# A change to a kernel

A Trainium2 kernel in raw Bass. Each change is traced through the code before it is run; then its result is given, and at the end why.

## The inputs

From the reference program:

~~~python
D_MODEL = 2048
BATCH = 1
SEQ = 256
DEPTH = 2
N_A = (DEPTH + 1) // 2
N_B = DEPTH - N_A
D_RNN = D_MODEL
LRU_BLOCK = 256
N_BLK = D_RNN // LRU_BLOCK
CONV_W = 4
LRU_C = 8.0
N_HEADS = D_MODEL // 128
NOPE_D = 128
ROPE_D = 64
QK_D = NOPE_D + ROPE_D
V_D = 128
Q_LORA = 512
KV_LORA = 512
ROPE_THETA = 10000.0
Q_BLOCK = 128
D_FF = ((8 * D_MODEL // 3 + 255) // 256) * 256
NORM_EPS = 1e-6
kernel_name = "yoco_rglru_mla_hybrid"
_drawn_inputs = setup_inputs
def setup_inputs(seed: int = 0) -> dict:
    key = jax.random.key(seed)
    ks = jax.random.split(key, 32)
    f32 = jnp.float32
    def w(k, shape, fan_in):
        return jax.random.normal(k, shape, f32) * (fan_in ** -0.5)
    def gain(k, shape):
        return 1.0 + 0.02 * jax.random.normal(k, shape, f32)
    def bias(k, shape):
        return 0.02 * jax.random.normal(k, shape, f32)
    x = jax.random.normal(ks[0], (BATCH, SEQ, D_MODEL), f32)
    offset = jax.random.randint(ks[1], (BATCH, 1), 0, 1024, dtype=jnp.int32)
    positions = offset + jnp.arange(SEQ, dtype=jnp.int32)[None, :]
    u = jax.random.uniform(ks[2], (N_A, D_RNN), f32, minval=0.9, maxval=0.999)
    a0 = u ** (1.0 / LRU_C)
    lru_lambda = jnp.log(a0) - jnp.log1p(-a0)
    return {
        "x": x,
        "positions": positions,
        "norm_mix": gain(ks[3], (DEPTH, D_MODEL)),
        "norm_ffn": gain(ks[4], (DEPTH, D_MODEL)),
        "lru_w_in": w(ks[5], (N_A, D_MODEL, 2 * D_RNN), D_MODEL),
        "lru_b_in": bias(ks[6], (N_A, 2 * D_RNN)),
        "lru_conv_w": w(ks[7], (N_A, CONV_W, D_RNN), CONV_W),
        "lru_conv_b": bias(ks[8], (N_A, D_RNN)),
        "lru_w_gate": w(ks[9], (N_A, N_BLK, LRU_BLOCK, 2 * LRU_BLOCK), LRU_BLOCK),
        "lru_b_gate": bias(ks[10], (N_A, N_BLK, 2 * LRU_BLOCK)),
        "lru_lambda": lru_lambda,
        "lru_w_out": w(ks[11], (N_A, D_RNN, D_MODEL), D_RNN),
        "lru_b_out": bias(ks[12], (N_A, D_MODEL)),
        "kv_norm_in": gain(ks[13], (D_MODEL,)),
        "w_dkv": w(ks[14], (D_MODEL, KV_LORA + ROPE_D), D_MODEL),
        "kv_latent_norm": gain(ks[15], (KV_LORA,)),
        "w_ukv": w(ks[16], (KV_LORA, N_HEADS, NOPE_D + V_D), KV_LORA),
        "k_norm": gain(ks[17], (QK_D,)),
        "w_dq": w(ks[18], (N_B, D_MODEL, Q_LORA), D_MODEL),
        "q_latent_norm": gain(ks[19], (N_B, Q_LORA)),
        "w_uq": w(ks[20], (N_B, Q_LORA, N_HEADS, QK_D), Q_LORA),
        "q_norm": gain(ks[21], (N_B, QK_D)),
        "w_o": w(ks[22], (N_B, N_HEADS * V_D, D_MODEL), N_HEADS * V_D),
        "ffn_w_in": w(ks[23], (DEPTH, D_MODEL, 2 * D_FF), D_MODEL),
        "ffn_w_out": w(ks[24], (DEPTH, D_FF, D_MODEL), D_FF),
    }
def setup_inputs(seed=0):
    import zlib
    import numpy as np
    out = dict(_drawn_inputs(seed))
    spreads = {}
    factors = {'norm_mix': 4.633,
     'norm_ffn': 2.833,
     'lru_b_gate': 8.0,
     'kv_norm_in': 8.0,
     'kv_latent_norm': 8.0,
     'k_norm': 8.0,
     'q_latent_norm': 8.0,
     'q_norm': 8.0,
     'lru_b_out': 2.974}
    for name, (base, spread) in spreads.items():
        noise = np.random.default_rng([zlib.crc32(name.encode()), seed]).standard_normal(out[name].shape)
        drawn = base * np.exp(spread * noise) if base else spread * noise
        out[name] = __import__('jax').numpy.asarray(drawn.astype(out[name].dtype))
    for name, factor in factors.items():
        out[name] = (out[name] * factor).astype(out[name].dtype)
    return out
~~~

## The kernel

This version passes the check below. Parts that the changes do not touch are left out, as marked.

~~~python
from contextlib import ExitStack
import numpy as np
import concourse.bass as bass
from concourse import mybir
F32 = mybir.dt.float32
F32R = mybir.dt.float32r
I32 = mybir.dt.int32
ALU = mybir.AluOpType
ACT = mybir.ActivationFunctionType
AX = mybir.AxisListType
P = 128
SEQ = 256
NT = SEQ // P
D = 2048
KT = D // P
FF = 5632
W = 512
KC = 4
FB = FF // W
NB = D // W
HEADS, NOPE, ROPE, QK, VD = 16, 128, 64, 192, 128
PAIRS = HEADS // 2
KV_LORA = Q_LORA = 512
DKV = KV_LORA + ROPE
HALF = DKV // 2
LT = KV_LORA // P
EPS = 1e-6
SCALE = 1.0 / float(np.sqrt(QK))
NEG = -1e30
C_REC = 0
C_GATE = C_REC + 16
C_GEL = C_GATE + 4
C_LOUT = C_GEL + 16
C_UP0 = C_LOUT + 16
C_DOWN0 = C_UP0 + 8 * FB
C_DKV = C_DOWN0 + 4 * FB
C_DQ = C_DKV + 8
C_PAIR = C_DQ + 4
C_WO = C_PAIR + 2 * PAIRS
C_UP1 = C_WO + 16
C_DOWN1 = C_UP1 + 8 * FB
CHUNKS = C_DOWN1 + 4 * FB
DOWN_C = (C_LOUT, C_DOWN0, C_WO, C_DOWN1)
DOWN_G = (4, FB, 4, FB)
DOWN_G0 = (0, 4, 4 + FB, 8 + FB)
HI0 = {"x": 0, "lru": 16, 0: 80, 1: 96, "mix": 112, 2: 128}
LO0 = {"x": 0, 0: 16, 1: 32, "mix": 48, 2: 64}
G_MIX0, G_FFN0, G_KV, G_MIX1, G_FFN1, G_CKV, G_CQ, G_KN, G_QN = 0, 16, 32, 48, 64, 80, 84, 88, 89
ROWS_A = 90
B_IN, CONV_W, CONV_B = 0, 32, 96
ROWS_B = 112
B_GATE, LAM = 0, 32
ROWS_C = 48
def act_slot(g):
    return 4 * g if g < 2 else 8 + 4 * (g % 2)
TWO_PI = (6.28125, float(np.floor((2 * np.pi - 6.28125) * 2 ** 20) / 2 ** 20))
TWO_PI += (float(2 * np.pi - sum(TWO_PI)),)
PI_DOWN = 3.1415925
def build_program(nc, a, out):
    x, positions = a["x"], a["positions"]
    ctx = ExitStack()
    with ctx:
        def sb(name, shape, dt=F32, stack=ctx):
            return stack.enter_context(nc.sbuf_tensor(name, shape, dt))
        def sem(name):
            return ctx.enter_context(nc.semaphore(name))
        h = sb("h", [P, NT, D])
        act_hi = sb("act_hi", [P, KT, SEQ], F32R)
        act_lo = sb("act_lo", [P, KT, SEQ], F32R)
        raw = sb("raw", [P, 4, KC, W])
        w_hi = sb("w_hi", [P, 4, KC, W], F32R)
        w_lo = sb("w_lo", [P, 4, KC, W], F32R)
        gtmp = sb("gtmp", [P, NT, W])
        utmp = sb("utmp", [P, 4, 260])
        ident = sb("ident", [P, P])
        mask = sb("mask", [P, 3 * P])
        cols = sb("cols", [P, 3, P])
        decay = sb("decay", [P, 2, KT])
        stats = sb("stats", [P, 80])
        minus_half = sb("minus_half", [P, 8])
        rope_c = sb("rope_c", [P, 2, NT, ROPE])
        rope_s = sb("rope_s", [P, 2, NT, ROPE])
        with nc.sbuf_tensor("feat", [P, 4 * FB, SEQ], F32) as feat:
            pass
        with ExitStack() as over:
            sb("feat_0_27", [P, 28, SEQ], F32, over)
            rec_split = sb("rec_split", [P, 4, 2, 2, SEQ], F32R, over)
        with ExitStack() as over:
            sb("feat_0_15", [P, 16, SEQ], F32, over)
            v_sb = sb("v_sb", [P, 2, NT, 2, VD], F32, over)
            kn = sb("kn", [P, NT, 2, NOPE], F32, over)
            kr = sb("kr", [P, NT, 2, ROPE], F32, over)
            qn = sb("qn", [P, NT, 2, QK], F32, over)
            qr = sb("qr", [P, NT, 2, ROPE], F32, over)
            rot = sb("rot", [P, NT, 2, ROPE], F32, over)
            kr_all = sb("kr_all", [P, NT, ROPE], F32, over)
            rot_k = sb("rot_k", [P, NT, ROPE], F32, over)
            knT = sb("knT", [P, 2, SEQ], F32, over)
            qnT = sb("qnT", [P, 2, SEQ], F32, over)
            krT = sb("krT", [P, SEQ], F32, over)
            qrT = sb("qrT", [P, 2, SEQ], F32, over)
            pT = sb("pT", [P, 2, 3 * P], F32, over)
        with ExitStack() as over:
            sb("feat_0_19", [P, 20, SEQ], F32, over)
            bout = sb("bout", [P, D], F32, over)
# ... lines 106 to 114 left out
        xn = flat[:, 0:NT * D].rearrange("p (t d) -> p t d", t=NT)
        ckr = flat[:, 0:NT * DKV].rearrange("p (t d) -> p t d", t=NT)
        cq = flat[:, 5 * SEQ:5 * SEQ + NT * Q_LORA].rearrange("p (t d) -> p t d", t=NT)
        gi = gtmp[:, :, :].rearrange("p t w -> p (t w)").rearrange("p (a b) -> p a b", a=4)
        probs = utmp[:, :, :].rearrange("p a b -> p (a b)")[:, 0:2 * 3 * P].rearrange("p (e k) -> p e k", e=2)
        sq = gtmp[:, :, :].rearrange("p t w -> p (t w)")[:, 0:NT * 2 * QK].rearrange("p (t e d) -> p t e d", t=NT, e=2)
        junk = utmp[:, :, :].rearrange("p a b -> p (a b)")[:, 0:2 * W].rearrange("p (t w) -> p t w", t=NT)
        ps = [ctx.enter_context(nc.psum_tensor(f"bank{i}", [P, W], F32)) for i in range(8)]
        SS_X, SS_D, SS_T, RS = 0, 2, 10, 12
        SS_C, RS_C, SS_Q, RS_Q, SS_KR = 20, 22, 24, 26, 28
        SS_K, RS_K, SS_QH, RS_QH = 30, 34, 38, 42
        MX, NMX, PSUMS, RPS = 46, 50, 54, 58
# ... lines 127 to 131 left out
        raw_in = [sem(f"raw_in{s}") for s in range(4)]
        w_hi_done = sem("w_hi_done")
        w_lo_done = sem("w_lo_done")
        chunk_used = sem("chunk_used")
        consts = sem("consts")
        cols_mm = sem("cols_mm")
# ... lines 138 to 218 left out
            yield rows[0:16, 0, :], a["norm_mix"][0].rearrange("(r c) -> r c", c=P)
            yield rows[16:32, 0, :], a["norm_ffn"][0].rearrange("(r c) -> r c", c=P)
            yield rows[32:48, 0, :], a["kv_norm_in"].rearrange("(r c) -> r c", c=P)
            yield rows[48:64, 0, :], a["norm_mix"][1].rearrange("(r c) -> r c", c=P)
            yield rows[64:80, 0, :], a["norm_ffn"][1].rearrange("(r c) -> r c", c=P)
            yield rows[80:84, 0, :], a["kv_latent_norm"].rearrange("(r c) -> r c", c=P)
            yield rows[84:88, 0, :], a["q_latent_norm"][0].rearrange("(r c) -> r c", c=P)
            yield rows[88:89, 0, :], a["k_norm"][0:NOPE].rearrange("(r c) -> r c", c=P)
            yield rows[89:90, 0, :], a["q_norm"][0, 0:NOPE].rearrange("(r c) -> r c", c=P)
            yield rows[0:32, 1, :], a["lru_b_in"][0].rearrange("(r c) -> r c", c=P)
            yield rows[32:96, 1, :], a["lru_conv_w"][0].rearrange("w (r c) -> (w r) c", c=P)
            yield rows[96:112, 1, :], a["lru_conv_b"][0].rearrange("(r c) -> r c", c=P)
            yield rows[0:32, 2, :], a["lru_b_gate"][0].rearrange("n (r c) -> (n r) c", c=P)
            yield rows[32:48, 2, :], a["lru_lambda"][0].rearrange("(r c) -> r c", c=P)
        def rope_loads():
            yield posi[:, :], positions[0].rearrange("(t p) -> p t", p=P)
            yield invf[:, :], a["inv_freq"][0:1, :].broadcast_to([P, 32])
            yield rope_g[:, 0, :], a["k_norm"][NOPE:QK].rearrange("(o d) -> o d", o=1).broadcast_to([P, ROPE])
            yield rope_g[:, 1, :], a["q_norm"][0:1, NOPE:QK].broadcast_to([P, ROPE])
        vec_loads, rope_in_loads = list(vector_loads()), list(rope_loads())
        VEC_ALL, ROPE_ALL = 16 * len(vec_loads), 16 * len(rope_in_loads)
        @block.sync
        def _(sp_):
            for t in range(NT):
                sp_.dma_start(h[:, t, :], x[0, t * P:(t + 1) * P, :]).then_inc(x_in[t], 16)
            def load(m, s, src, dst=None):
                if not (isinstance(m, int) and m == 0):
                    sp_.wait_ge(w_lo_done, 4 * m + s - 3)
                sp_.dma_start(raw[:, s, :, :] if dst is None else dst, src).then_inc(raw_in[s], 16)
            def tile_rows(w, r, c, width=W):
                return w[r:r + KC * P, :].rearrange("(k p) n -> p k n", p=P)[:, :, bass.ds(c, width)]
            w_in = a["lru_w_in"][0]
            for dst, src in vec_loads[:6]:
                sp_.dma_start(dst, src, allow_slow_non_contiguous=True).then_inc(vec_in, 16)
            for s in range(4):
                if s == 1:
                    sp_.wait_ge(vec_in, VEC_ALL)
                load(0, s, tile_rows(w_in, s * KC * P, D))
            with sp_.Fori(1, NB) as j:
                for s in range(4):
                    load(j + C_REC // 4, s, tile_rows(w_in, s * KC * P, j * W + D))
            gate_rows = a["lru_w_gate"][0].rearrange("n d e -> (n d) e")
            for s in range(4):
                load(C_GATE // 4, s, tile_rows(gate_rows, s * KC * P, 0))
            with sp_.Fori(0, NB) as j:
                for s in range(4):
                    load(j + C_GEL // 4, s, tile_rows(w_in, s * KC * P, j * W))
            def down(w, c0, groups):
                by_group = w.rearrange("(g k p) n -> p g k n", k=KC, p=P)
                with sp_.Fori(0, groups) as g:
                    for b in range(NB):
                        src = by_group[:, bass.ds(g, 1), :, b * W:(b + 1) * W]
                        load(g + c0 // 4, b, src.rearrange("p g k n -> p (g k) n"))
            def up(w, c0):
                with sp_.Fori(0, FB) as i:
                    for c in range(8):
                        col = i * W + (c // 4) * FF
                        load(2 * i + (c0 // 4 + c // 4), c % 4, tile_rows(w, (c % 4) * KC * P, col))
            down(a["lru_w_out"][0], C_LOUT, 4)
            up(a["ffn_w_in"][0], C_UP0)
            down(a["ffn_w_out"][0], C_DOWN0, FB)
            for j in range(8):
                src = a["w_dkv"][2 * j * P:(2 * j + 2) * P, :].rearrange("(k p) n -> p k n", p=P)
                dst = raw[:, j % 4, :, :].rearrange("p k n -> p (k n)")[:, 0:2 * DKV]
                load((C_DKV + j) // 4, j % 4, src, dst.rearrange("p (k n) -> p k n", k=2))
            for s in range(4):
                load(C_DQ // 4, s, tile_rows(a["w_dq"][0], s * KC * P, 0))
            w_ukv = a["w_ukv"].rearrange("c h d -> c (h d)")
            w_uq = a["w_uq"][0].rearrange("c h d -> c (h d)")
            with sp_.Fori(0, PAIRS // 2) as i:
                for u in range(2):
                    load(i + C_PAIR // 4, 2 * u, tile_rows(w_ukv, 0, i * (2 * W) + u * W))
                    dst = raw[:, 2 * u + 1, :, :].rearrange("p k n -> p (k n)")[:, 0:KC * 2 * QK]
                    load(i + C_PAIR // 4, 2 * u + 1, tile_rows(w_uq, 0, i * (4 * QK) + u * 2 * QK, 2 * QK),
                         dst.rearrange("p (k n) -> p k n", k=KC))
            down(a["w_o"][0], C_WO, 4)
            up(a["ffn_w_in"][1], C_UP1)
            down(a["ffn_w_out"][1], C_DOWN1, FB)
            out_v = out[0].rearrange("(t p) d -> p t d", p=P)
            for b in range(NB):
                sp_.wait_ge(h_done, 3 * NB + b + 1)
                sp_.dma_start(out_v[:, :, b * W:(b + 1) * W], h[:, :, b * W:(b + 1) * W]).then_inc(stored, 16)
            sp_.wait_ge(stored, 16 * NB)
        def col(row_tile, c):
            return cols[:, row_tile, c:c + 1]
        def stat(c, n=1):
            return stats[:, c:c + n]
        gain = {"x": G_MIX0, 0: G_FFN0, 1: G_KV, "mix": G_MIX1, 2: G_FFN1}
        def hT_psum(b, q):
            return ps[2 * b + q // 2][:, (q % 2) * SEQ:(q % 2 + 1) * SEQ]
        def lru_bank(idx, q):
            return ps[4 * (idx % 2) + q][:, 0:SEQ]
        def latent_psum(i, q):
            return ps[6 - 2 * i + q // 2][:, (q % 2) * SEQ:(q % 2 + 1) * SEQ]
        def kv_psum(t):
            return ps[t][:, :].rearrange("p (e d) -> p e d", e=2)
        def q_psum(t):
            return ps[2 + t][:, 0:2 * QK].rearrange("p (e d) -> p e d", e=2)
        def seen(t):
            return slice(0, P) if t == 0 else slice(P, 3 * P)
        def score_psum(e, t):
            return ps[4 + e][:, seen(t)]
        def prob(e, t):
            return probs[:, e, seen(t)]
        def mask_of(t):
            return mask[:, 0:P] if t == 0 else mask[:, P:3 * P]
        def gate_block_done(eng, n):
            if n % 2:
                eng.wait_ge(chunk_used, C_GATE + n // 2 + 1)
            else:
                eng.wait_ge(gate_half, n // 2 + 1)
        def source_ready(eng, d, g):
            if d == 0:
                eng.wait_ge(y_done, g + 1)
            elif d == 2:
                eng.wait_ge(o_done, 2 * g + 2)
            else:
                f0 = FB * (d // 2)
                eng.wait_ge(gT_act, g + (f0 + 1))
                eng.wait_ge(gT_dve, g + (f0 + 1))
        def chunk_size(n):
            return 2 * DKV if C_DKV <= n < C_DQ else KC * W
        def flat_chunk(buf, s, size):
            return buf[:, s, :, :].rearrange("p k n -> p (k n)")[:, 0:size]
        @block.scalar
        def _(act):
            A = nc.scalar
            def split(m, s):
                if isinstance(m, int) and 4 * m + s >= CHUNKS:
                    return
                size = chunk_size(4 * m + s) if isinstance(m, int) else KC * W
                act.wait_ge(raw_in[s], 16 * m + 16)
                if not (isinstance(m, int) and m == 0):
                    act.wait_ge(chunk_used, 4 * m + s - 3)
                A.activation(flat_chunk(w_hi, s, size), flat_chunk(raw, s, size), ACT.Copy).then_inc(w_hi_done, 1)
            def act_tiles(kind, b):
                if kind != "x":
                    act.wait_ge(hT_mm, kind * NB + b + 1)
                for q in range(4):
                    k = 4 * b + q
                    if kind == "x" and q % 2 == 0:
                        act.wait_ge(xT_mm, k // 2 + 1)
                    A.activation(act_hi[:, k, :], hT_psum(b, q), ACT.Copy,
                                 scale=col(0, gain[kind] + k)).then_inc(act_hi_done, 1)
                    if kind == 1 and q % 2:
                        A.activation(feat[:, k - 1:k + 1, :].rearrange("p a b -> p (a b)"), ps[2 * b + q // 2][:, :],
                                     ACT.Copy).then_inc(hT_copied, 1)
            def squares(d, b):
                act.wait_ge(h_done, d * NB + b + 1)
                if d + b:
                    act.wait_ge(h_sq, d * NB + b)
                for t in range(NT):
                    i = A.activation(junk[:, t, :], h[:, t, b * W:(b + 1) * W], ACT.Square,
                                     accum_out=stat(SS_D + NB * t + b))
                i.then_inc(h_sq, 1)
            def stationary(d, g, slot):
                source_ready(act, d, g)
                if not isinstance(g, int) or g >= 4:
                    act.wait_ge(chunk_used, 4 * g + (DOWN_C[d] - 4))
                elif d == 2:
                    act.wait_ge(chunk_used, DOWN_C[d] - (g == 0))
                else:
                    act.wait_ge(chunk_used, DOWN_C[d] - 3 + g)
                A.activation(act_hi[:, slot:slot + 4, :], feat[:, bass.ds(4 * g, 4), :], ACT.Copy).then_inc(st_hi, 1)
            def gT_out(i, n):
                act.wait_ge(gT_mm, n)
                A.activation(feat[:, bass.ds(4 * i, 2), :], ps[4][:, :].rearrange("p (a b) -> p a b", a=2),
                             ACT.Copy).then_inc(gT_act, 1)
            def down(d):
                def group(g, slot_next, last=False):
                    for b in range(NB):
                        if b == 0 and isinstance(g, int) and g == 0 and d in (1, 3):
                            gT_out(FB - 1, FB * (d // 2) + FB)
                        if b == 0 and not last:
                            stationary(d, g + 1, slot_next)
                        if last and d < 3:
                            squares(d, b)
                            if b >= 1:
                                act_tiles(d, b - 1)
                        split(g + (DOWN_C[d] // 4 + 1), b)
                if DOWN_G[d] > 4:
                    group(0, act_slot(1))
                    group(1, act_slot(2))
                    with act.Fori(0, (DOWN_G[d] - 3) // 2) as i:
                        for u in range(2):
                            group(2 * i + (2 + u), act_slot(3 + u))
                else:
                    for g in range(DOWN_G[d] - 1):
                        group(g, act_slot(g + 1))
                group(DOWN_G[d] - 1, None, last=True)
            def up(f, c0, d):
                def body(i, first):
                    for c in range(8):
# ... lines 412 to 415 left out
                        if c == 3:
                            act.wait_ge(chunk_used, 8 * i + (c0 + 4))
                            if first:
                                act.wait_ge(rstd_done, d + 1)
# ... lines 420 to 422 left out
                            k.then_inc(silu_done, 1)
                        split(2 * i + ((c0 + c + 4) // 4), c % 4)
                        if c == 5 and isinstance(i, int) and i == FB - 1:
                            stationary(d + 1, 0, act_slot(0))
                body(0, True)
# ... lines 428 to 430 left out
            for dst, src in vec_loads[6:]:
                act.dma_start(dst, src, allow_slow_non_contiguous=True).then_inc(vec_in, 16)
            act.wait_ge(x_rstd, 1)
            A.activation(xn[:, 0, :], h[:, 0, :], ACT.Copy, scale=stat(RS)).then_inc(xn_done, 1)
            act.wait_ge(cols_done, 3)
            act_tiles("x", 0)
# ... lines 437 to 443 left out
            def rec_hi_block(n):
                act.wait_ge(conv_done, n // 2 + 1)
                if n == 0:
                    act.wait_ge(rope_done, 1)
                    act.wait_ge(decay_done, 1)
                if n >= 4:
                    gate_block_done(act, n - 4)
                A.activation(rec_split[:, n % 4, 0, :, :], feat[:, 2 * n:2 * n + 2, :], ACT.Copy).then_inc(rec_hi, 1)
            for n in range(C_REC, C_GATE):
                j = n // 4
# ... lines 454 to 461 left out
                if n % 4 == 3:
                    act.wait_ge(chunk_used, n + 1)
                    if j:
                        act.wait_ge(conv_done, j)
# ... lines 466 to 484 left out
            def decay_tiles(k0):
                act.wait_ge(act_hi_done, HI0["lru"] + 16 + 2 * k0 + 8)
                if k0 == 0:
                    act.wait_ge(decay_done, 1)
                    act.wait_ge(chunk_used, C_GEL)
                if k0 >= 8:
                    act.wait_ge(scan_done, k0 - 4)
# ... lines 492 to 501 left out
            def sqrt_batch(bt):
                act.wait_ge(z_done, 2 * (bt + 1))
                s8 = feat[:, 16 + 8 * bt:24 + 8 * bt, :]
                A.activation(s8, s8, ACT.Sqrt).then_inc(sqrt_done, 1)
            for s in range(16):
                n = C_GEL + s
                if s % 4 == 3:
                    j = s // 4
                    act.wait_ge(chunk_used, n + 1)
                    if j:
                        act.wait_ge(y_done, j)
# ... lines 513 to 527 left out
            for j in range(8):
                if j == 0:
                    act_tiles(1, 3)
                    act.wait_ge(hT_copied, 8)
                    act.wait_ge(act_lo_done, LO0[1] + 16)
                act.wait_ge(chunk_used, C_DKV + j + 1)
                for k in (2 * j, 2 * j + 1):
                    A.activation(act_hi[:, k, :], feat[:, k, :], ACT.Copy,
                                 scale=col(0, G_MIX1 + k)).then_inc(act_hi_done, 1)
                if j == 7:
# ... lines 538 to 549 left out
                    i.then_inc(c_sq, 1)
                split((C_DKV + j + 4) // 4, j % 4)
            def latent_hi(i, g0):
                act.wait_ge(cT_mm, i + 1)
                for q in range(LT):
                    A.activation(act_hi[:, 4 * i + q, :], latent_psum(i, q), ACT.Copy,
                                 scale=col(0, g0 + q)).then_inc(c_hi, 1)
            for j in range(4):
                if j == 2:
                    latent_hi(0, G_CKV)
                if j == 3:
                    act.wait_ge(chunk_used, C_DQ + 4)
                    act.wait_ge(c_sq, 1)
                    for t in range(NT):
                        if t:
                            act.wait_ge(cq_done, 1)
                        A.activation(junk[:, t, :], ps[4 + t][:, :], ACT.Square, scale=stat(RS + 4 + t),
                                     accum_out=stat(SS_Q + t)).then_inc(cq_sq, 1)
                split((C_DQ + j + 4) // 4, j)
            def pair(m, u, live=True, mid=True, old=True, first=False, last=False):
                p = 2 * m + u
                def values():
                    act.wait_ge(k_norm, p + 1)
                    for t in range(NT):
                        i = A.activation(v_sb[:, u, t, :, :], kv_psum(t)[:, :, NOPE:NOPE + VD], ACT.Copy)
                    i.then_inc(v_done, 1)
                if old:
                    for e in range(2):
                        act.wait_ge(s_max, 2 * p - 3 + e)
                        for t in range(NT):
                            sl = prob(e, t)
                            i = A.activation(sl, sl, ACT.Exp, bias=stat(NMX + 2 * e + t),
                                             accum_out=stat(PSUMS + 2 * e + t))
                    i.then_inc(s_exp, 1)
                if first:
                    latent_hi(1, G_CQ)
                if live:
                    act.wait_ge(chunk_used, 2 * p + (C_PAIR + 1))
                    if not first:
                        act.wait_ge(q_ss, p)
                    for t in range(NT):
                        i = A.activation(sq[:, t, :, 0:NOPE], kv_psum(t)[:, :, 0:NOPE], ACT.Square)
                    i.then_inc(k_sq, 1)
                if mid:
                    act.wait_ge(t_mm, p)
                    A.activation(knT[:, :, :].rearrange("p e s -> p (e s)"), ps[4][:, :], ACT.Copy, scale=col(0, G_KN))
                    A.activation(qnT[:, :, :].rearrange("p e s -> p (e s)"), ps[5][:, :], ACT.Copy,
                                 scale=col(0, G_QN)).then_inc(t_act, 1)
                if live:
                    split(m + (C_PAIR // 4 + 1), 2 * u)
                if old:
                    act.wait_ge(pt_mm, p - 1)
                    A.activation(pT[:, 0, :], ps[7][:, 0:3 * P], ACT.Copy).then_inc(pt_act, 1)
                if first:
                    values()
                if live:
                    act.wait_ge(chunk_used, 2 * p + (C_PAIR + 2))
                    act.wait_ge(k_ss, p + 1)
                    for t in range(NT):
                        i = A.activation(sq[:, t, :, :], q_psum(t), ACT.Square)
                    i.then_inc(q_sq, 1)
                if old:
                    act.wait_ge(o_mm, p - 1)
                    A.activation(feat[:, bass.ds(2 * p - 4, 2), :], ps[7][:, :].rearrange("p (e s) -> p e s", e=2),
                                 ACT.Copy).then_inc(o_done, 1)
                if live:
                    if not first:
                        values()
                    if last:
                        stationary(2, 0, act_slot(0))
                    split(m + (C_PAIR // 4 + 1), 2 * u + 1)
            pair(0, 0, mid=False, old=False, first=True)
            pair(0, 1, old=False)
            with act.Fori(1, PAIRS // 2 - 1) as m:
                pair(m, 0)
                pair(m, 1)
            pair(PAIRS // 2 - 1, 0)
            pair(PAIRS // 2 - 1, 1, last=True)
            pair(PAIRS // 2, 0, live=False)
            pair(PAIRS // 2, 1, live=False, mid=False)
            down(2)
            up(1, C_UP1, 2)
            down(3)
        @block.vector
        def _(dve):
            V = nc.vector
            def split(m, s):
                if isinstance(m, int) and 4 * m + s >= CHUNKS:
                    return
                size = chunk_size(4 * m + s) if isinstance(m, int) else KC * W
                dve.wait_ge(w_hi_done, 4 * m + s + 1)
                V.tensor_tensor(flat_chunk(w_lo, s, size), flat_chunk(raw, s, size),
                                flat_chunk(w_hi, s, size).bitcast(F32), ALU.subtract).then_inc(w_lo_done, 1)
            def lo_tile(k, src, g):
                return V.scalar_tensor_tensor(out=act_lo[:, k, :], in0=src, scalar=g,
                                              in1=act_hi[:, k, :].bitcast(F32), op0=ALU.mult, op1=ALU.subtract)
            def act_tiles(kind, b):
                for q in range(4):
                    k = 4 * b + q
                    if q % 2 == 0:
                        dve.wait_ge(act_hi_done, HI0[kind] + k + 2)
                        if kind == 1:
                            dve.wait_ge(hT_copied, k // 2 + 1)
                    lo_tile(k, hT_psum(b, q), col(0, gain[kind] + k)).then_inc(act_lo_done, 1)
            def update(d, b):
                dve.wait_ge(chunk_used, DOWN_C[d] + 4 * (DOWN_G[d] - 1) + b + 1)
                if d == 0 and b == 0:
                    dve.wait_ge(bout_added, 1)
                for t in range(NT):
                    hb = h[:, t, b * W:(b + 1) * W]
                    i = V.tensor_tensor(hb, hb, ps[2 * b + t][:, :], ALU.add)
                i.then_inc(h_done, 1)
            def stationary(g, slot, n):
                dve.wait_ge(st_hi, n)
                V.tensor_tensor(act_lo[:, slot:slot + 4, :], feat[:, bass.ds(4 * g, 4), :],
                                act_hi[:, slot:slot + 4, :].bitcast(F32), ALU.subtract).then_inc(st_lo, 1)
            def gT_out(i, n):
                dve.wait_ge(gT_mm, n)
                V.tensor_copy(feat[:, bass.ds(4 * i + 2, 2), :],
                              ps[5][:, :].rearrange("p (a b) -> p a b", a=2)).then_inc(gT_dve, 1)
            def down(d):
                def group(g, slot_next, last=False):
                    for b in range(NB):
                        if b == 0 and isinstance(g, int) and g == 0 and d in (1, 3):
                            gT_out(FB - 1, FB * (d // 2) + FB)
                        if b == 0 and not last:
                            stationary(g + 1, slot_next, g + (DOWN_G0[d] + 2))
                        if last:
                            update(d, b)
                            if d < 3 and b >= 1:
                                act_tiles(d, b - 1)
                        split(g + (DOWN_C[d] // 4 + 1), b)
                if DOWN_G[d] > 4:
                    group(0, act_slot(1))
                    group(1, act_slot(2))
                    with dve.Fori(0, (DOWN_G[d] - 3) // 2) as i:
                        for u in range(2):
                            group(2 * i + (2 + u), act_slot(3 + u))
                else:
                    for g in range(DOWN_G[d] - 1):
                        group(g, act_slot(g + 1))
                group(DOWN_G[d] - 1, None, last=True)
                if d < 3:
                    dve.wait_ge(h_sq, NB * (d + 1))
# ... lines 694 to 697 left out
            def up(f, c0, d):
                def body(i, first):
                    for c in range(8):
# ... lines 701 to 704 left out
                        if c == 7:
                            dve.wait_ge(chunk_used, 8 * i + (c0 + 8))
                            dve.wait_ge(silu_done, i + (FB * f + 1))
                            for t in range(NT):
# ... lines 709 to 720 left out
            def step(ins):
                n_prep[0] += 1
                ins.then_inc(prep, 1)
                dve.wait_ge(prep, n_prep[0])
# ... lines 725 to 728 left out
            def reduce_angle(dst, tmp, shift, quarter):
                r, n = ang[:, dst, :, :], ang[:, tmp, :, :]
                step(V.tensor_scalar(r, ang[:, 0, :, :], float(1 / (2 * np.pi)), shift, ALU.mult, ALU.add))
                step(V.tensor_scalar(n, r, 12582912.0, None, ALU.add))
                step(V.tensor_scalar(n, n, -12582912.0, None, ALU.add))
                step(V.scalar_tensor_tensor(out=r, in0=n, scalar=-TWO_PI[0], in1=ang[:, 0, :, :],
                                            op0=ALU.mult, op1=ALU.add))
                for part in TWO_PI[1:]:
                    step(V.scalar_tensor_tensor(out=r, in0=n, scalar=-part, in1=r, op0=ALU.mult, op1=ALU.add))
                step(V.tensor_scalar(r, r, quarter, PI_DOWN, ALU.add, ALU.min))
                step(V.tensor_scalar(r, r, -PI_DOWN, None, ALU.max))
# ... lines 740 to 752 left out
            def rec_lo_block(n):
                dve.wait_ge(rec_hi, n + 1)
                V.tensor_tensor(rec_split[:, n % 4, 1, :, :], feat[:, 2 * n:2 * n + 2, :],
                                rec_split[:, n % 4, 0, :, :].bitcast(F32), ALU.subtract).then_inc(rec_lo, 1)
# ... lines 757 to 812 left out
            def gain_of_input(hb):
                t4 = feat[:, 16 + 4 * hb:20 + 4 * hb, :]
                dve.wait_ge(tanh_done, 4 * hb + 4)
                V.scalar_tensor_tensor(out=t4, in0=feat[:, 40:44, :], scalar=1.0, in1=t4, op0=ALU.add,
                                       op1=ALU.mult).then_inc(z_step, 1)
                dve.wait_ge(z_step, hb + 1)
                V.tensor_scalar(t4, t4, 1e-34, None, ALU.max).then_inc(z_done, 1)
            def scans(bt):
                dve.wait_ge(sqrt_done, bt + 1)
                dve.wait_ge(ix_done, 4 * (bt + 1))
                s8 = feat[:, 16 + 8 * bt:24 + 8 * bt, :]
                V.tensor_tensor(s8, s8, feat[:, 8 * bt:8 * bt + 8, :], ALU.mult).then_inc(b_done, 1)
                dve.wait_ge(b_done, bt + 1)
                for k in range(8 * bt, 8 * bt + 8):
                    V.tensor_tensor_scan(feat[:, k, :], feat[:, 32 + k % 8, :], feat[:, 16 + k, :], 0.0,
                                         ALU.mult, ALU.add).then_inc(scan_done, 1)
# ... lines 829 to 855 left out
            dve.wait_ge(rope_done, 1)
            kraw = ckr[:, :, KV_LORA:DKV]
            V.tensor_tensor(rot_k[:, :, 0:32], kraw[:, :, 32:64], rope_s[:, 0, :, 0:32], ALU.mult)
            V.tensor_tensor(rot_k[:, :, 32:64], kraw[:, :, 0:32], rope_s[:, 0, :, 32:64], ALU.mult)
# ... lines 860 to 863 left out
            def latent_norm(i, buf, rs):
                dve.wait_ge(c_rstd, i + 1)
                for t in range(NT):
                    k = V.tensor_scalar(buf[:, t, 0:KV_LORA], buf[:, t, 0:KV_LORA], stat(rs + t), None, ALU.mult)
                k.then_inc(c_norm, 1)
            def latent_lo(i, g0):
                for q in range(LT):
                    if q % 2 == 0:
                        dve.wait_ge(c_hi, LT * i + q + 2)
                    lo_tile(4 * i + q, latent_psum(i, q), col(0, g0 + q)).then_inc(c_lo, 1)
            latent_norm(0, ckr, RS_C)
            split((C_DKV + 7 + 4) // 4, 3)
            for j in range(4):
                if j == 2:
                    latent_lo(0, G_CKV)
                if j == 3:
                    dve.wait_ge(chunk_used, C_DQ + 4)
                    for t in (1, 0):
                        if t == 0:
# ... lines 883 to 886 left out
                    latent_norm(1, cq, RS_Q)
                split((C_DQ + j + 4) // 4, j)
            def pair(m, u, live=True, mid=True, old=True, last=False):
                p = 2 * m + u
# ... lines 891 to 900 left out
                                        ALU.mult).then_inc(s_max, 1)
                if old:
                    dve.wait_ge(s_exp, p - 1)
                    V.reciprocal(stat(RPS, 4), stat(PSUMS, 4)).then_inc(s_step, 1)
                    dve.wait_ge(s_step, 3 * p - 3)
                    for e in range(2):
                        for t in range(NT):
                            i = V.tensor_scalar(prob(e, t), prob(e, t), stat(RPS + 2 * e + t), None, ALU.mult)
                    i.then_inc(p_done, 1)
                if mid:
                    dve.wait_ge(t_mm, p)
                    V.tensor_copy(krT[:, :], ps[6][:, 0:SEQ])
                    for e in range(2):
                        rows_e = slice(e * ROPE, (e + 1) * ROPE)
                        i = V.tensor_copy(qrT[rows_e, e, :], ps[6][rows_e, SEQ:2 * SEQ])
                    i.then_inc(t_dve, 1)
                if live and not mid:
                    latent_lo(1, G_CQ)
                if live:
                    dve.wait_ge(k_sq, p + 1)
                    V.tensor_reduce(stat(SS_K, 4), sq[:, :, :, 0:NOPE], AX.X, ALU.add).then_inc(k_ss, 1)
                if old:
                    dve.wait_ge(pt_mm, p - 1)
                    V.tensor_copy(pT[:, 1, :], ps[6][:, 0:3 * P]).then_inc(pt_dve, 1)
                if isinstance(m, int) and p == PAIRS:
                    split(C_WO // 4, 2)
                if mid:
                    split(m + (C_PAIR // 4 + (u + 1) // 2), (2 * u + 3) % 4)
                if live:
                    dve.wait_ge(k_rs, p + 1)
                    for t in range(NT):
                        rs = stat(RS_K + 2 * t, 2)[:, :, None]
                        V.tensor_tensor(kn[:, t, :, :], kv_psum(t)[:, :, 0:NOPE], rs.broadcast_to([P, 2, NOPE]),
                                        ALU.mult)
                        i = V.tensor_tensor(kr[:, t, :, :], kr_all[:, t, None, :].broadcast_to([P, 2, ROPE]),
                                            rs.broadcast_to([P, 2, ROPE]), ALU.mult)
                    i.then_inc(k_norm, 1)
                if live:
                    dve.wait_ge(q_sq, p + 1)
                    V.tensor_reduce(stat(SS_QH, 4), sq[:, :, :, :], AX.X, ALU.add).then_inc(q_ss, 1)
                    if last:
                        stationary(0, act_slot(0), DOWN_G0[2] + 1)
                    else:
                        split(m + (C_PAIR // 4 + 1), 2 * u)
                    dve.wait_ge(q_rs, p + 1)
                    for t in range(NT):
                        rs = stat(RS_QH + 2 * t, 2)[:, :, None]
                        i = V.tensor_tensor(qn[:, t, :, :], q_psum(t), rs.broadcast_to([P, 2, QK]), ALU.mult)
                    i.then_inc(q_step, 1)
                    dve.wait_ge(q_step, 2 * p + 1)
                    for t in range(NT):
                        sn = rope_s[:, 1, t, None, :].broadcast_to([P, 2, ROPE])
                        cs = rope_c[:, 1, t, None, :].broadcast_to([P, 2, ROPE])
                        V.tensor_tensor(rot[:, t, :, 0:32], qn[:, t, :, NOPE + 32:QK], sn[:, :, 0:32], ALU.mult)
                        V.tensor_tensor(rot[:, t, :, 32:64], qn[:, t, :, NOPE:NOPE + 32], sn[:, :, 32:64], ALU.mult)
                        i = V.tensor_tensor(qr[:, t, :, :], qn[:, t, :, NOPE:QK], cs, ALU.mult)
                    i.then_inc(q_step, 1)
                    dve.wait_ge(q_step, 2 * p + 2)
                    V.tensor_tensor(qr[:, :, :, :].rearrange("p t e d -> p (t e d)"),
                                    qr[:, :, :, :].rearrange("p t e d -> p (t e d)"),
                                    rot[:, :, :, :].rearrange("p t e d -> p (t e d)"), ALU.add).then_inc(q_norm, 1)
            pair(0, 0, mid=False, old=False)
            pair(0, 1, old=False)
            with dve.Fori(1, PAIRS // 2 - 1) as m:
                pair(m, 0)
                pair(m, 1)
            pair(PAIRS // 2 - 1, 0)
            pair(PAIRS // 2 - 1, 1, last=True)
            pair(PAIRS // 2, 0, live=False)
            pair(PAIRS // 2, 1, live=False, mid=False)
            down(2)
            up(1, C_UP1, 2)
            down(3)
        @block.gpsimd
        def _(pool):
            G = nc.gpsimd
            n_pool = [0]
            def step(ins):
                n_pool[0] += 1
                ins.then_inc(pool_step, 1)
                pool.wait_ge(pool_step, n_pool[0])
            for dst, src in rope_in_loads:
                pool.dma_start(dst, src, allow_slow_non_contiguous=True).then_inc(rope_in, 16)
            pool.dma_start(bout[:, :], a["lru_b_out"][0:1, :].broadcast_to([P, D])).then_inc(bout_in, 16)
            G.memset(minus_half[:, :], -0.5)
            G.memset(stat(QK_EPS4, 4), QK * EPS)
            G.memset(stat(INV_QK4, 4), 1.0 / QK)
            G.memset(utmp[:, :, 0:3], 0.0)
            G.memset(ident[:, :], 0.0)
# ... lines 990 to 997 left out
            def rstd(ss, rs, n, width, signal):
                step(G.tensor_scalar(stat(rs, n), stat(ss, n), 1.0 / width, EPS, ALU.mult, ALU.add))
                G.tensor_tensor(stat(rs, n), stat(rs, n), minus_half[:, 0:n], ALU.pow).then_inc(signal, 1)
# ... lines 1001 to 1049 left out
        def _(pe):
            T = nc.tensor
            def products(outs, k, t_of, s, kk, c0, width, first, last):
                for t in range(NT):
                    hi, lo = (buf[:, k, t * P:(t + 1) * P] for buf in (act_hi, act_lo))
                    passes = ((hi, w_hi), (hi, w_lo), (lo, w_hi))
                    for n, (x_part, w_part) in enumerate(passes):
                        wp = t_of(w_part, s, kk)[:, c0:c0 + width]
                        i = T.matmul(outs[t], x_part, wp, start=first and n == 0, stop=last and n == 2)
                return i
            def chunk_rows(buf, s, kk):
                return buf[:, s, kk, :]
            def chunk(m, s, outs, k0, first, last, width=W, rows_of=chunk_rows, between=None, at=2):
                pe.wait_ge(w_lo_done, 4 * m + s + 1)
                for kk in range(KC):
                    if kk == at and between:
                        between()
                    i = products(outs, k0 + kk, rows_of, s, kk, 0, width, first and kk == 0, last and kk == KC - 1)
                i.then_inc(chunk_used, 1)
            def transpose_h(d, b):
                pe.wait_ge(h_done, d * NB + b + 1)
                for q in range(4):
                    for t in range(NT):
                        k = 4 * b + q
                        i = T.transpose(hT_psum(b, q)[:, t * P:(t + 1) * P], h[:, t, k * P:(k + 1) * P], ident[:, :])
                i.then_inc(hT_mm, 1)
            def down_block(d, g, slot, b, first=False, last=False, between=None):
                if b == 0:
                    pe.wait_ge(st_lo, g + (DOWN_G0[d] + 1))
# ... lines 1079 to 1102 left out
            def down(d):
                def group(g, slot, first=False, last=False):
                    for b in range(NB):
                        down_block(d, g, slot, b, first, last)
# ... lines 1107 to 1117 left out
            def transpose_g(n):
                pe.wait_ge(g_done, n)
                for q in range(4):
                    for t in range(NT):
                        i = T.transpose(ps[4 + q // 2][:, (q % 2) * SEQ + t * P:(q % 2) * SEQ + (t + 1) * P],
                                        gtmp[:, t, q * P:(q + 1) * P], ident[:, :])
                i.then_inc(gT_mm, 1)
# ... lines 1125 to 1157 left out
            def lru_tiles(idx, s, kks, move, first, last):
                for kk in kks:
                    x_hi, x_lo = move(kk)
                    for q in range(4):
                        wh, wl = (buf[:, s, kk, q * P:(q + 1) * P] for buf in (w_hi, w_lo))
                        for n, (w_part, x_part) in enumerate(((wh, x_hi), (wh, x_lo), (wl, x_hi))):
                            i = T.matmul(lru_bank(idx, q), w_part, x_part, start=first and kk == kks[0] and n == 0,
                                         stop=last and kk == kks[-1] and n == 2)
                return i
            def in_block(idx, m, first):
                for s in range(4):
                    if first:
                        pe.wait_ge(act_lo_done, max(8, 4 * (s + 1)))
                    pe.wait_ge(w_lo_done, 4 * m + s + 1)
                    lru_tiles(idx, s, range(4), lambda kk: (act_hi[:, 4 * s + kk, :], act_lo[:, 4 * s + kk, :]),
                              s == 0, s == 3).then_inc(chunk_used, 1)
            for j in range(NB):
                if j >= 2:
                    pe.wait_ge(act_hi_done, HI0["lru"] + 4 * (j - 1))
                in_block(j, j, j == 0)
            for n in range(8):
                pe.wait_ge(act_hi_done, HI0["lru"] + 4 * (n + 3))
                pe.wait_ge(rec_lo, n + 1)
                pe.wait_ge(w_lo_done, C_GATE + n // 2 + 1)
                kks = (2 * (n % 2), 2 * (n % 2) + 1)
                i = lru_tiles(4 + n, n // 2, kks, lambda kk: (rec_split[:, n % 4, 0, kk % 2, :],
                                                              rec_split[:, n % 4, 1, kk % 2, :]), True, True)
                i.then_inc(chunk_used if n % 2 else gate_half, 1)
            with pe.Fori(0, NB // 2) as j2:
                for u in range(2):
# ... lines 1188 to 1192 left out
            for j in range(8):
                pe.wait_ge(act_lo_done, LO0[1] + max(8, 4 * (j // 2 + 1)))
                pe.wait_ge(w_lo_done, C_DKV + j + 1)
                for kk in range(2):
                    for hf in range(2):
                        def dkv_rows(buf, s, r):
                            return flat_chunk(buf, s, 2 * DKV)[:, r * DKV:(r + 1) * DKV]
                        i = products((ps[2 * hf][:, 0:HALF], ps[2 * hf + 1][:, 0:HALF]), 2 * j + kk, dkv_rows, j % 4,
                                     kk, hf * HALF, HALF, j + kk == 0, j == 7 and kk == 1)
                i.then_inc(chunk_used, 1)
                if j == 0:
                    transpose_h(1, 3)
            def transpose_latent(i, buf):
                pe.wait_ge(c_norm, i + 1)
                for q in range(LT):
                    for t in range(NT):
                        k = T.transpose(latent_psum(i, q)[:, t * P:(t + 1) * P], buf[:, t, q * P:(q + 1) * P],
                                        ident[:, :])
                k.then_inc(cT_mm, 1)
# ... lines 1212 to 1216 left out
            def q_rows(buf, s, kk):
                return flat_chunk(buf, s, KC * 2 * QK)[:, kk * 2 * QK:(kk + 1) * 2 * QK]
            def transpose_heads(p, old):
# ... lines 1220 to 1232 left out
                i.then_inc(t_mm, 1)
            def transpose_probs(p, mid=True):
                pe.wait_ge(p_done, p - 1)
                if mid:
                    pe.wait_ge(t_dve, p)
                for e in range(2):
                    for c in range(3):
                        i = T.transpose(ps[7 - e][:, c * P:(c + 1) * P], probs[:, e, c * P:(c + 1) * P], ident[:, :])
                i.then_inc(pt_mm, 1)
            def attend(p, u):
                pe.wait_ge(pt_act, p - 1)
                pe.wait_ge(pt_dve, p - 1)
                for e in range(2):
                    T.matmul(ps[7][:, e * SEQ:(e + 1) * SEQ], v_sb[:, u, 0, e, :], pT[:, e, 0:SEQ],
                             start=True, stop=False)
                    i = T.matmul(ps[7][:, e * SEQ + P:(e + 1) * SEQ], v_sb[:, u, 1, e, :], pT[:, e, SEQ:3 * P],
                                 start=False, stop=True)
                i.then_inc(o_mm, 1)
            def scores(p):
                pe.wait_ge(t_act, p)
                pe.wait_ge(t_dve, p)
                if isinstance(p, int) and p == 1:
                    pe.wait_ge(qz_done, 1)
                for e in range(2):
                    for t in range(NT):
                        queries, keys = slice(t * P, (t + 1) * P), slice(0, (t + 1) * P)
                        T.matmul(score_psum(e, t), qnT[:, e, queries], knT[:, e, keys], start=True, stop=False)
                        i = T.matmul(score_psum(e, t), qrT[:, e, queries], krT[:, keys], start=False, stop=True)
                i.then_inc(s_mm, 1)
            def pair(m, u, mid=True, old=True):
                p = 2 * m + u
                if mid:
                    pe.wait_ge(v_done, p)
                    pe.wait_ge(k_norm, p)
                else:
                    pe.wait_ge(ckr_done, 4)
                    pe.wait_ge(c_lo, LT)
                chunk(m + C_PAIR // 4, 2 * u, (ps[0][:, :], ps[1][:, :]), 0, True, True,
                      between=None if mid else lambda: transpose_latent(1, cq), at=3)
                if mid:
                    transpose_heads(p, old)
                else:
                    pe.wait_ge(c_lo, 2 * LT)
                chunk(m + C_PAIR // 4, 2 * u + 1, (ps[2][:, 0:2 * QK], ps[3][:, 0:2 * QK]), LT, True, True,
                      2 * QK, q_rows, between=(lambda: transpose_probs(p)) if old else None)
                if old:
                    attend(p, u)
                if mid:
                    scores(p)
# ... lines 1282 to 1298 left out
NAMES = ["x", "positions", "norm_mix", "norm_ffn", "lru_w_in", "lru_b_in", "lru_conv_w", "lru_conv_b", "lru_w_gate",
         "lru_b_gate", "lru_lambda", "lru_w_out", "lru_b_out", "kv_norm_in", "w_dkv", "kv_latent_norm", "w_ukv",
         "k_norm", "w_dq", "q_latent_norm", "w_uq", "q_norm", "w_o", "ffn_w_in", "ffn_w_out"]
def kernel(**inputs):
# ... lines 1303 to 1308 left out
    for name, arr in arrays.items():
        aps[name] = nc.dram_tensor(f"in_{name}", arr.shape, mybir.dt.from_np(arr.dtype), kind="ExternalInput").ap()
        feeds[f"in_{name}"] = arr
    out = nc.dram_tensor("out", (1, SEQ, D), F32, kind="ExternalOutput").ap()
# ... lines 1313 to 1316 left out
~~~

## The check

Each version is built for the chip and then run in the instruction-level simulator with its race detector on. The run must end, and the outputs must be finite and agree with the reference within bounds. A version can fail by a data race, a semaphore race, a deadlock, NaN or inf, wrong values, a read of memory that it has not written, or a refusal by the build. The simulator fills memory that was never written with NaN and refuses most reads of bytes that still belong to an earlier tile.

## Change 1, to the kernel above

~~~diff
--- before.py
+++ after.py
@@ -67,8 +67,9 @@
         h = sb("h", [P, NT, D])
         act_hi = sb("act_hi", [P, KT, SEQ], F32R)
         act_lo = sb("act_lo", [P, KT, SEQ], F32R)
-        raw = sb("raw", [P, 4, KC, W])
         w_hi = sb("w_hi", [P, 4, KC, W], F32R)
+        with nc.sbuf_tensor("raw", [P, 4, KC, W], F32) as raw:
+            pass
         w_lo = sb("w_lo", [P, 4, KC, W], F32R)
         gtmp = sb("gtmp", [P, NT, W])
         utmp = sb("utmp", [P, 4, 260])
@@ -243,7 +244,7 @@
                 sp_.dma_start(h[:, t, :], x[0, t * P:(t + 1) * P, :]).then_inc(x_in[t], 16)
             def load(m, s, src, dst=None):
                 if not (isinstance(m, int) and m == 0):
-                    sp_.wait_ge(w_lo_done, 4 * m + s - 3)
+                    sp_.wait_ge(chunk_used, 4 * m + s - 3)
                 sp_.dma_start(raw[:, s, :, :] if dst is None else dst, src).then_inc(raw_in[s], 16)
             def tile_rows(w, r, c, width=W):
                 return w[r:r + KC * P, :].rearrange("(k p) n -> p k n", p=P)[:, :, bass.ds(c, width)]
@@ -350,7 +351,7 @@
                 act.wait_ge(raw_in[s], 16 * m + 16)
                 if not (isinstance(m, int) and m == 0):
                     act.wait_ge(chunk_used, 4 * m + s - 3)
-                A.activation(flat_chunk(w_hi, s, size), flat_chunk(raw, s, size), ACT.Copy).then_inc(w_hi_done, 1)
+                A.activation(flat_chunk(w_hi, s, size), flat_chunk(w_lo, s, size).bitcast(F32), ACT.Copy).then_inc(w_hi_done, 1)
             def act_tiles(kind, b):
                 if kind != "x":
                     act.wait_ge(hT_mm, kind * NB + b + 1)
@@ -638,7 +639,7 @@
                     return
                 size = chunk_size(4 * m + s) if isinstance(m, int) else KC * W
                 dve.wait_ge(w_hi_done, 4 * m + s + 1)
-                V.tensor_tensor(flat_chunk(w_lo, s, size), flat_chunk(raw, s, size),
+                V.tensor_tensor(flat_chunk(w_lo, s, size), flat_chunk(w_lo, s, size).bitcast(F32),
                                 flat_chunk(w_hi, s, size).bitcast(F32), ALU.subtract).then_inc(w_lo_done, 1)
             def lo_tile(k, src, g):
                 return V.scalar_tensor_tensor(out=act_lo[:, k, :], in0=src, scalar=g,
~~~

### Trace

1. Hunks in order.
   - Allocation: `raw` [P,4,KC,W] is opened after `w_hi` and closed by `pass`, so `w_lo` is the next allocation.
   - `load`: wait moves from `w_lo_done` to `chunk_used`, same number 4m+s-3.
   - ACT `split`: source becomes `w_lo` bitcast to F32.
   - DVE `split`: in0 becomes `w_lo` bitcast to F32, output still `w_lo`.

2. Where does `w_lo` land? `feat` already uses this idiom: opened, closed with `pass`, then laid over by `feat_0_27` plus `rec_split`, and again by `feat_0_15` and others. Those overlays need a closed tensor's space to be handed out again from the same base. `raw` and `w_lo` both take 4*4*512*4 = 32768 B per partition, so `w_lo` starts and ends where `raw` did. Total space falls by 32 KiB. The bytes ACT reads as `w_lo` are those that the DMA wrote as `raw`.

3. Is the DMA's overwrite ordered? Chunk n=4m+s shares slot s with chunk n-4. Earlier users of the slot are the DMA of n-4, ACT's read, DVE's write and PE's reads. The load waits for `chunk_used` >= n-3, the count after n-4 is finished.
   - m=1, s=0: value 1, after chunk 0's last matmul.
   - Gate, m=4, s=3: value 16, chunk 15 done. For the later reuse of gate chunk 16's slot, m=5, s=0 needs 17: `chunk_used if n % 2 else gate_half` gives chunk 16 its one increment at n=1, after both halves.
   - Last chunk, n = CHUNKS-1: waits CHUNKS-4, chunk CHUNKS-5 finished.
   
   The Trainium skill's TensorE page says matmuls start and complete in program order, so the increment on a chunk's last matmul covers its earlier ones. PE had waited `w_lo_done` for that chunk, DVE had waited `w_hi_done`, ACT had waited `raw_in`. All four older accesses are ordered before the DMA.

4. Does `chunk_used` serve for `down_block`, whose body is partly left out? ACT's own `split` waits for the same `4 * m + s - 3` before overwriting `w_hi`, and DVE's write of `w_lo` follows only through `w_hi_done`. The new wait has the same bound as those overwrites; the unseen lines are not guessed at.

5. Is ACT's read before DVE's write? DVE does `dve.wait_ge(w_hi_done, 4 * m + s + 1)`, and that increment sits on the ACT instruction that reads. It completes before DVE starts. DVE's own read of the DMA bytes is ordered through ACT's `raw_in[s]` wait of 16m+16: one DMA per slot per m, and with the new wait the previous one in the slot had long landed.

6. Does subtracting in place give the right low part? in0 and out have the same pattern and 4-byte element, so each element is read before its own result is written. The Vector page's overlap warning concerns the two-port mode and partial overlap; `tensor_tensor` has no two-port mode. Result is raw - hi, as before. Inputs start on the same partition. F32R output still rounds what PE reads.

7. Short chunks. `w_dkv` loads 2*576 = 1152 elements and `chunk_size` is 1152: matched. `w_uq` loads 4*384 = 1536 elements but `split` spans 2048. Elements 1536 to 2047 formerly held older raw data; now they hold the previous chunk's low parts. Were they ever unwritten? Slots 1 and 3 got full 2048-element chunks from chunk 0 on, and again in DQ. The values stay finite, and `q_rows` takes only 4*384 = 1536. ACT's read of DVE's old tail is ordered through `chunk_used`.

8. Deadlock? The load of n now needs PE's chunk n-4, which needs only splits of n-4 and activations. ACT's `split` of n already needed that same count, so no engine waits on a new event earlier than it did; only prefetch is lost. Chunks 0 to 3 have no wait. The `vec_in` wait before s=1 depends on DMAs issued by SP earlier and by ACT at its start; neither needs a weight chunk. The final stores need `h_done`, after all loads.

9. Semaphore race? `chunk_used` increments in the printed code all come from PE, in order; SP is one more waiter with no clear. Waits accept values by >=, and other engines use them already. `raw_in[s]` has at most one load in flight, so 16 per load is unambiguous.

10. Nothing found fails. The riskiest access is the DMA into `w_lo`'s bytes while PE may read them, closed by `sp_.wait_ge(chunk_used, 4 * m + s - 3)`. Remaining doubt is the unseen lines naming `raw` or `w_lo`. The forecast is that it passes, with less prefetch.

Verdict before the run: it passes the check (chance of passing: 92 in 100).

### Result

The version read memory that it had not written, or went out of bounds.

~~~text
RuntimeError: Attempt to read data for sbuf tensor w_lo (id: 11) accessed memory that's potentially conflicting with
  - raw (line 71, 
~~~

## Trying a fix

The message, cut after `line 71`, says that a read through `w_lo` (id 11) met bytes belonging to `raw`, the allocation on that line. `load` writes through `raw`; the changed ACT `split` then reads `w_lo`, which has written nothing there. The changed DVE `in0` has the same slip. Step 2 equated addresses, not owners. Both reads must name `raw`, DVE's output staying `w_lo`. That alone would fail later: a `w_uq` load writes 4*384 = 1536 elements, while `split` spans 2048, so its last 512 belong to the previous low parts in `w_lo`. Those splits must stop at 1536, in `Fori` too. Writing the DMA through `w_lo` would instead put unrounded F32 into a tensor that matmuls read as F32R.

~~~diff
--- before.py
+++ after.py
@@ -339,4 +339,6 @@
                 eng.wait_ge(gT_dve, g + (f0 + 1))
         def chunk_size(n):
+            if C_PAIR <= n < C_WO and n % 2:
+                return KC * 2 * QK
             return 2 * DKV if C_DKV <= n < C_DQ else KC * W
         def flat_chunk(buf, s, size):
@@ -345,12 +347,12 @@
         def _(act):
             A = nc.scalar
-            def split(m, s):
+            def split(m, s, loop_size=KC * W):
                 if isinstance(m, int) and 4 * m + s >= CHUNKS:
                     return
-                size = chunk_size(4 * m + s) if isinstance(m, int) else KC * W
+                size = chunk_size(4 * m + s) if isinstance(m, int) else loop_size
                 act.wait_ge(raw_in[s], 16 * m + 16)
                 if not (isinstance(m, int) and m == 0):
                     act.wait_ge(chunk_used, 4 * m + s - 3)
-                A.activation(flat_chunk(w_hi, s, size), flat_chunk(w_lo, s, size).bitcast(F32), ACT.Copy).then_inc(w_hi_done, 1)
+                A.activation(flat_chunk(w_hi, s, size), flat_chunk(raw, s, size), ACT.Copy).then_inc(w_hi_done, 1)
             def act_tiles(kind, b):
                 if kind != "x":
@@ -619,5 +621,5 @@
                     if last:
                         stationary(2, 0, act_slot(0))
-                    split(m + (C_PAIR // 4 + 1), 2 * u + 1)
+                    split(m + (C_PAIR // 4 + 1), 2 * u + 1, KC * 2 * QK)
             pair(0, 0, mid=False, old=False, first=True)
             pair(0, 1, old=False)
@@ -635,10 +637,10 @@
         def _(dve):
             V = nc.vector
-            def split(m, s):
+            def split(m, s, loop_size=KC * W):
                 if isinstance(m, int) and 4 * m + s >= CHUNKS:
                     return
-                size = chunk_size(4 * m + s) if isinstance(m, int) else KC * W
+                size = chunk_size(4 * m + s) if isinstance(m, int) else loop_size
                 dve.wait_ge(w_hi_done, 4 * m + s + 1)
-                V.tensor_tensor(flat_chunk(w_lo, s, size), flat_chunk(w_lo, s, size).bitcast(F32),
+                V.tensor_tensor(flat_chunk(w_lo, s, size), flat_chunk(raw, s, size),
                                 flat_chunk(w_hi, s, size).bitcast(F32), ALU.subtract).then_inc(w_lo_done, 1)
             def lo_tile(k, src, g):
@@ -927,5 +929,5 @@
                     split(C_WO // 4, 2)
                 if mid:
-                    split(m + (C_PAIR // 4 + (u + 1) // 2), (2 * u + 3) % 4)
+                    split(m + (C_PAIR // 4 + (u + 1) // 2), (2 * u + 3) % 4, KC * 2 * QK)
                 if live:
                     dve.wait_ge(k_rs, p + 1)
~~~

Each chunk's bytes are written and read as `raw`, then written by DVE and read by PE as `w_lo`, so every read meets its own last writer. Inside `Fori`, odd pair slots have m 1 and 2, always short; integer m uses `chunk_size`, so `C_WO` chunks stay full. Space is unchanged. The remaining risk is a left-out reader, or a checker that objects to one instruction reading `raw` and writing `w_lo` at the same addresses. Chance of passing: 82 in 100.

The patched version passed the check.

The run confirms that reading as `raw`, with odd pair chunks cut to 1536 elements, passes; the patched version was not run on a chip. Neither the shorter span nor the `raw` reads were tested alone, and no DMA through `w_lo` was run. The patch only quiets the check: the buffer addresses, the waits and the weights used stay the same, and the splits of `w_uq` chunks merely leave out a tail that `q_rows` does not read. The overlay and the `chunk_used` wait stay.

## Why change 1 failed

The rule that decides the case stands in the check's text: most reads of bytes that still belong to an earlier tile are refused. Before the change `raw` had bytes of its own, written by DMA and read by both splits under that one name, the unused tail of a `w_uq` slot included.

By the printed code, the waits order DMA, ACT and DVE over the same addresses and layout, so a chip would read the intended weights (not run): only the checker objects.

The trace in hindsight. Step 2 went wrong. It said "The bytes ACT reads as `w_lo` are those that the DMA wrote as `raw`" and took equal addresses as sufficient. That sentence already holds the two differing names.

The overlay idiom cited as precedent did not support the new read. In the printed code `feat` and `rec_split` are each written and read under their own name: `rec_hi_block` writes `rec_split` and `rec_lo_block` reads `rec_split`.

Step 5 closed the order of the DMA and ACT correctly, but order does not transfer ownership. Step 7 saw that `split` spans 2048 elements where the DMA writes 1536, and asked whether the tail was written, finite and ordered. In change 1 that tail was last written by DVE as `w_lo` and read as `w_lo`, so the differing names lay in the 1536 elements before it; the tail became a question of names only when the patch read `raw`. Step 10 left its doubt to unseen lines, although the deciding pair, `load` and ACT's `split`, is printed. The counts in steps 3 and 8 stand, and the patched version keeps the waits that they rest on. Step 8's clause "no engine waits on a new event earlier than it did" leaves out SP, whose loads now wait for `chunk_used`; its conclusion holds, since ACT's `split` of the same chunk already needed that count.

To carry over. When a change overlays two SBUF tensors, check for each read that the same tensor name last wrote every byte in its span, including the tail beyond a shorter DMA; matching addresses and correct waits alone do not satisfy this checker.
